# A change to a kernel

A Trainium2 kernel in raw Bass. Each change is traced through the code before it is run; then its result is given, and at the end why.

## The inputs

From the reference program:

~~~python
D_MODEL = 1024
BATCH = 1
SEQ = 256
DEPTH = 2
CHUNK = 64
N_META = 16
Q_BLOCK = 128
EPS = 1e-5
N_A_LAYERS = DEPTH // 2
N_B_LAYERS = DEPTH - N_A_LAYERS
DIFF_HEAD_DIM = 64
DIFF_HEADS = D_MODEL // (2 * DIFF_HEAD_DIM)
DIFF_V_DIM = 2 * DIFF_HEAD_DIM
ROPE_THETA = 500000.0
ROT_DIM = DIFF_HEAD_DIM // 4
MLA_HEADS = D_MODEL // 64
MLA_NOPE = 64
MLA_ROPE = 32
MLA_V = 64
Q_LORA = 3 * D_MODEL // 8
KV_LORA = D_MODEL // 4
MLA_ROPE_THETA = 10000.0
D_FF = 128 * ((8 * D_MODEL // 3 + 127) // 128)
CONV_W = 3
HEAD_DIM = 64
N_HEADS_A = D_MODEL // (2 * HEAD_DIM)
N_HEADS_B = D_MODEL // (2 * HEAD_DIM)
N_KV_B = N_HEADS_B // 4
N_HEADS_C = D_MODEL // HEAD_DIM
WINDOW_B = 128
DILATION_PAIRS = ((128, 1), (512, 4), (2048, 16))
BLOCK = 128
D_FF_2 = 4 * D_MODEL
EPS_2 = 1e-6
EVEN_IN_WIDTH = 3 * N_HEADS_A * HEAD_DIM + N_HEADS_B * HEAD_DIM + 2 * N_KV_B * HEAD_DIM
EVEN_MIX_WIDTH = (N_HEADS_A + N_HEADS_B) * HEAD_DIM
ODD_MIX_WIDTH = N_HEADS_C * HEAD_DIM
def setup_inputs(seed=0):
    out = dict(first_inputs(seed))
    for name, value in second_inputs(seed + 1).items():
        if name != "x":
            out[name + "_2"] = value
    return out
def setup_inputs(seed=0):
    import zlib
    import numpy as np
    out = dict(_drawn_inputs(seed))
    spreads = {}
    factors = {'a_sub_norm': 2.834,
     'kv_norm': 8.0,
     'kv_a_norm': 8.0,
     'b_attn_norm': 8.0,
     'b_q_a_norm': 8.0,
     'ffn_norm': 2.823,
     'ffn_conv_b': 8.0,
     'g_mix_2': 4.286,
     'a_q_gain_2': 8.0,
     'a_k_gain_2': 8.0,
     'b_q_gain_2': 8.0,
     'b_k_gain_2': 8.0,
     'c_q_gain_2': 8.0,
     'c_k_gain_2': 8.0,
     'b_sinks_2': 24.304}
    for name, (base, spread) in spreads.items():
        noise = np.random.default_rng([zlib.crc32(name.encode()), seed]).standard_normal(out[name].shape)
        drawn = base * np.exp(spread * noise) if base else spread * noise
        out[name] = __import__('jax').numpy.asarray(drawn.astype(out[name].dtype))
    for name, factor in factors.items():
        out[name] = (out[name] * factor).astype(out[name].dtype)
    return out
~~~

## The kernel

This version passes the check below. Parts that the changes do not touch are left out, as marked.

~~~python
from contextlib import ExitStack
import numpy as np
import concourse.bass as bass
from concourse import mybir
F32 = mybir.dt.float32
F32R = mybir.dt.float32r
ALU = mybir.AluOpType
ACT = mybir.ActivationFunctionType
AX = mybir.AxisListType
ds = bass.ds
P = 128
D = 1024
META = 16
SEQ = 256
T = META + SEQ
KC = D // P
# ... lines 17 to 43 left out
LINEARS = (
    ("a_in",     12, 1, 24,  8, 128,  256,    0, T,   "mix",   "A"),
# ... lines 46 to 78 left out
               + [(4, "v", m, 2, 512 * (m % 2)) for m in (4, 5, 0, 1, 2, 3)]
               + [(4 + g, k, g if k == "r" else 2 * g + m, kcs, at) for g in (1, 2, 3) for k, m, kcs, at in TWO_PAIRS])
LATENT_SIZES = (2048, 2048, 2048, 1664, 2048, 1664, 1664, 1664)
LIN_BANKS = {"a_in": ((0, 1, 2, 3, 5, 6), (0, 1)), "a_o": ((), (0, 1, 3, 4)),
             "e_in": ((0, 1, 6, 7), (0, 1)), "o_in": ((0, 1, 6, 3), (0, 1)),
             "b_in": ((0, 1, 2, 3, 4, 5) + (0, 1, 2) * 2, (0, 1)), "b_o": ((), (0, 1, 3, 4)),
# ... lines 85 to 91 stand in the diff
V_AT = (5, 6, 10, 12, 16, 18, 23, 25)
SUB_AT = (9, 11, 13, 17, 19, 21, 26, 28)
OUT_AT = (10, 12, 14, 18, 20, 22, 27, 29)
FIRST_AT = (0, 1, 6, 7)
PAIRS = 8
# ... lines 97 to 99 left out
def stages():
    made, sizes, turn, freed = {}, [], 0, {"A": 0, "D": 0, "G": HEAD}
    before = None
# ... lines 103 to 106 left out
        st.slot0, st.turn, st.before = len(sizes), turn, before
# ... lines 108 to 150 left out
def program(nc, tokens, weights, vecs, consts, even_bias, forget_w, out):
    ST, SIZES = stages()
    NSLOTS = len(SIZES)
    with ExitStack() as ctx:
        def sem(name):
            return ctx.enter_context(nc.semaphore(name))
        def sb(name, cols, dt=F32):
            return ctx.enter_context(nc.sbuf_tensor(name, [P, cols], dt))
# ... lines 159 to 182 left out
        both = sb("both", KC)
# ... lines 184 to 188 left out
        oA = overlay("A_", ("qk", 16 * T, F32), ("vT", 2 * T, F32), ("V", 2 * D, F32), ("Vm", D, F32), ("S", 4 * 416, F32),
# ... lines 190 to 195 left out
        oB = overlay("B_", ("k", 8 * T, F32), ("qn", 8 * T, F32), ("qr", 4 * T, F32), ("kr", T, F32), ("V", 2 * D, F32),
# ... lines 197 to 206 left out
        oE = overlay("E_", ("qk", 13 * SEQ, F32), ("V", 2 * 640, F32), *PAIR, ("bias", 16 * 384, F32), ("es", 16, F32), ("vT", SEQ, F32))
        oO = overlay("O_", ("qk", 16 * SEQ, F32), ("V", 2 * D, F32), *PAIR, ("fg", P, F32), ("fg_hi", P, F32R),
# ... lines 209 to 211 left out
        ps = ctx.enter_context(nc.psum_tensor("ps", [P, 8 * BANK], F32))
        def bank(b, lo=0, n=BANK, parts=slice(0, P)):
            return ps[parts, b * BANK + lo:b * BANK + lo + n]
        def c_(name, lo=0, n=None, parts=slice(0, P)):
            at = CST[name] + lo
# ... lines 217 to 233 left out
        mixed = sem("mixed")
# ... lines 235 to 272 left out
        x_rounded = sem("x_rounded")
# ... lines 274 to 287 left out
        x_rest = sem("x_rest")
# ... lines 289 to 305 left out
        freed = {"A": freedA, "D": freedD, "G": gated}
        def freed_by(st, turn):
# ... lines 308 to 310 left out
            if st.kind in ("mix", "latent"):
                by_d = turn in st.d_blocks
                e, n = "D" if by_d else "A", sum((s in st.d_blocks) == by_d for s in range(turn + 1))
# ... lines 314 to 335 left out
        def raw_x(x, gain, first, n, among=1, nth=0, of=None):
            p = Part()
            p.x, p.gain, p.first, p.n, p.among, p.nth = x, gain, first, n, among, nth
            if of is None:
                p.rounded, p.rest = take(x_rounded, KC * among), take(x_rest, KC * among)
            else:
                p.rounded, p.rest = of.rounded, of.rest
# ... lines 343 to 345 left out
        def split_x(chunks, x="x"):
            p = Part()
            p.x = x
            p.rounded, p.rest = take(x_rounded, chunks), take(x_rest, chunks)
# ... lines 350 to 354 left out
        def x_tile(p, which):
            return {"x": (x_hi, x_lo), "x2": (oX["x_hi"], oX["x_lo"])}[p.x][which]
        def heads(o, name, stage):
# ... lines 358 to 361 left out
            a.rdened, a.mixed, a.turned = take(rdened, PAIRS), take(mixed, PAIRS), take(turned, PAIRS)
# ... lines 363 to 365 left out
        def pairs(o, name, stage, vwidth):
# ... lines 367 to 369 left out
            a.end = MIX_AT[name][-1]
            a.scored, a.maxed, a.exped = take(scored, PAIRS), take(maxed, 4 * PAIRS), take(exped, 4 * PAIRS)
            a.rdened, a.mixed = take(rdened, PAIRS), take(mixed, PAIRS)
            a.pt_out, a.normed = take(pt_out, PAIRS), take(normed, PAIRS)
            if name == "B":
# ... lines 375 to 388 left out
        atA = heads(oA, "A", "a_in")
# ... lines 390 to 402 left out
        atB = pairs(oB, "B", "b_in", D)
# ... lines 404 to 412 left out
        atE = pairs(oE, "E", "e_in", 640)
        xE = split_x(KC, "x2")
# ... lines 415 to 418 left out
        atO = pairs(oO, "O", "o_in", D)
        xO = split_x(KC, "x2")
# ... lines 421 to 434 left out
        def unit_evicted(a, s):
            at = {0: (), 1: (0, 1)}.get(s, (s,))
            return [a.st.units.index(b) for b in at if b in a.st.units]
        def freed_d(st, s):
            return st.freed["D"] + st.d_blocks.index(s) + 1
        def unit_summed(a, s):
            later = range(2, 10) if a.name == "E" else (2,)
# ... lines 442 to 446 left out
        def q_of(a, n):
            return (8 + n if n < 4 else n - 4) if a.name == "E" else n
        def k_of(a, n):
            return (12 if n < 4 else n) if a.name == "E" else 8 + n
        def v_at(a, n, e):
            if a.name == "E":
                return 512 + 64 * e if n < 4 else 128 * (n - 4) + 64 * e
            return 128 * n + 64 * e
        def unit_of(a, block):
            return [qk_block(a, u) for u in range(a.n)].index(block)
        def v_blocks(a, n):
            at = v_at(a, n, 0)
            return max(i + 1 for i, q in enumerate([q for q in a.st.seq if q[1] == "v"])
# ... lines 460 to 465 stand in the diff
            out = []
            for j in range(st.slots):
                mine = [b for b, q in enumerate(st.seq) if q[0] == j]
                n = SIZES[st.slot0 + j + SPL]
                for half in range(2):
                    lo, hi = half * n // 2, (half + 1) * n // 2
                    users = [b for b in mine if lo < st.span[b][1] and hi > st.span[b][0]]
# ... lines 473 to 476 left out
        def from_x(p):
            return (lambda k, n: (x_tile(p, 0)[:, k * T:k * T + n], x_tile(p, 1)[:, k * T:k * T + n])), x_rest, \
                lambda k: p.rest + k + 1
        def from_raw(name):
            p = X[name]
            return (lambda k, n: (x_tile(p, 0)[:, k * T:k * T + n], x_tile(p, 1)[:, k * T:k * T + n])), x_rest, \
                lambda k: p.rest + raw_at(p, k)
# ... lines 484 to 486 left out
        src = {
# ... lines 488 to 493 left out
            "e_in": from_raw("mix0"), "e_o": from_x(xE),
# ... lines 495 to 497 left out
            "o_in": from_raw("mix1"), "f_o": from_x(xO),
        }
        SHUF = {"A": [(p + 8) % 16 if p < 16 else p for p in range(32)], "R": [(p + 16) % 32 for p in range(32)]}
        def freed_a(st, s):
            return st.freed["A"] + sum(b not in st.d_blocks for b in range(s + 1))
# ... lines 503 to 529 left out
        def _(sp):
            sp.dma_start(vec[:, 0:KC], vecs[:, 0:KC]).then_inc(gains_in, 16)
            def load(st, i, j):
# ... lines 533 to 539 left out
                if isinstance(i, int) and s == 0:
                    q = n // 4
                    sp.dma_start(raw[:, 0:2 * q], row[:, 0:2 * q]).then_inc(landed_first, 16)
                    for i, (lo, hi) in enumerate(((2, 4), (4, KC))):
                        sp.dma_start(h[:, lo * T:hi * T], tokens[:, lo * T:hi * T]).then_inc(tokens_in[i + 1], 16)
# ... lines 545 to 568 left out
        def _(pe):
            def passes(target, s, w_cols, xs, start, stop, parts=P):
                at = (s % SPL) * SLOT
                hi = w_hi[:, at + w_cols.start:at + w_cols.stop]
                lo = w_lo[:, at + w_cols.start:at + w_cols.stop]
                pe.matmul(target, hi, xs[0], start=start, stop=False)
                pe.matmul(target, hi, xs[1], start=False, stop=False)
                return pe.matmul(target, lo, xs[0], start=False, stop=stop)
            def slot(st, i, j, first):
# ... lines 578 to 591 left out
                for c, b in order:
# ... lines 593 to 615 left out
                    lo, n = 0, st.n
                    if st.kind == "gated" and b == 1 and st.layer == 1:
                        lo, n = META - st.first, SEQ
                    hi_x, lo_x = operand(kc, st.n)
                    xs = (hi_x[:, lo:lo + n], lo_x[:, lo:lo + n])
                    target = bank(bank_of(st, turn), 0, n, slice(0, st.mw))
                    w0 = c * st.width[j] + b * st.mw
                    mm = passes(target, s, slice(w0, w0 + st.mw), xs, kc == 0, kc == st.spg * st.kcs - 1)
                    if c == st.kcs - 1:
                        mm.then_inc(done, 1)
# ... lines 626 to 639 left out
            def mixed_part(st, s, c):
# ... lines 641 to 657 left out
                if kind == "qk":
                    mm = passes(bank(bank_of(st, s), 0, st.n), at, slice(w0, w1), x, c == 0, c == KC - 1)
                else:
# ... lines 661 to 664 left out
                    mm = pe.matmul(to, x[1], w_hi[:, at + w0:at + w1], start=False, stop=c == KC - 1)
                if c == KC - 1:
                    mm.then_inc(done, 1)
# ... lines 668 to 693 left out
            def latent_block(st, s, cs=None):
# ... lines 695 to 697 left out
                mm, last_half = None, None
                for c in range(kcs) if cs is None else cs:
# ... lines 700 to 722 left out
                    hi, lo = w_hi[:, at0 + w0:at0 + w0 + width], w_lo[:, at0 + w0:at0 + w0 + width]
                    if kind != "v":
                        mm = passes(to, slot_at, slice(w0, w0 + width), x, c == 0, c == kcs - 1)
# ... lines 726 to 735 left out
                    pe.matmul(to, x[0], lo, start=False, stop=False)
                    mm = pe.matmul(to, x[1], hi, start=False, stop=c == kcs - 1)
                if cs is None or kcs - 1 in cs:
                    mm.then_inc(done, 1)
            def latent_sum(b, blocks):
                pe.wait_ge(sq_made, blocks[-1] + 1)
                for m in blocks:
                    mm = pe.matmul(bank(b, 0, T), ones[:, :], oB["sq"][:, m * T:m * T + T], start=m == blocks[0], stop=m == blocks[-1])
                mm.then_inc(f_summed, 1)
# ... lines 745 to 756 left out
            def latent_scores(a, n):
# ... lines 758 to 771 left out
                for t, (col, nk) in enumerate(((0, 144), (144, T))):
# ... lines 773 to 777 left out
                    for e in range(2):
                        p, r = rope_rows_of(n, e), n // 2 * T
                        mm = pe.matmul(bank(3 + e, col, nk), oB["qr"][p, r + q0:r + q0 + P], oB["kr"][p, 0:nk],
                                       start=False, stop=True, tile_position=(p.start, 0))
                mm.then_inc(scored, 1)
            def latent_turn(a, n):
# ... lines 784 to 792 left out
                for e in range(2):
                    at = (n % 2 * 2 + e) * 416
                    for b, lo in enumerate((16, 160, 288)):
                        tr = pe.transpose(bank(5 + e, b * P, P), oB["S"][:, at + lo:at + lo + P], c_("ident", 0, P))
                tr.then_inc(turned, 1)
            def latent_mix(a, n):
# ... lines 799 to 804 left out
                if n:
                    pe.wait_ge(x_rest, xB.rest + n)
                vc = P * n
                for e in range(2):
                    at = 32 * (n // 2) + 4 * (n % 2) + 2 * e
                    pe.matmul(bank(7, 0, 2, slice(64 * e, 64 * e + 64)), oB["Vm"][0:META, vc + 64 * e:vc + 64 * e + 64],
                              oB["PTq"][0:META, at:at + 2], start=True, stop=True)
                for k, (lo, cols) in enumerate(((0, SEQ), (P, P))):
                    for e in range(2):
                        at = (n % 2 * 2 + e) * 384 + k * SEQ
                        pe.matmul(bank(7, 2 + lo, cols, slice(64 * e, 64 * e + 64)), oB["V"][:, k * D + vc + 64 * e:k * D + vc + 64 * e + 64],
                                  oB["PT"][:, at:at + cols], start=k == 0, stop=False)
                at = n % 2 * SEQ
                mm = pe.matmul(bank(7, 2, SEQ), oB["V3"][0:96, vc:vc + P], oB["PT3"][0:96, at:at + SEQ], start=False, stop=True)
                mm.then_inc(mixed, 1)
            def latent_steps(a, s):
                for n in pair_at(SCORES_AT, a, s):
                    latent_scores(a, n)
                for n in pair_at(TURN_AT, a, s):
                    latent_turn(a, n)
                for n in pair_at(MIX_AT, a, s):
# ... lines 826 to 841 left out
            def out_head(st, a, steps):
                pieces = [(b, c) for b in range(4) for c in range(4)] + [(b, c) for c in range(4, 8) for b in range(4)]
                for i, (b, c) in enumerate(pieces):
                    mm = out_part(st, a, b, c)
                    if a.name == "A" and (b, c) == (3, 3):
                        mm.then_inc(slot0_read, 1)
                    if i in PLACES[a.name]:
                        steps(PLACES[a.name].index(i))
                for half in range(2):
                    for b in range(4, 8):
                        for c in range(4 * half, 4 * half + 4):
                            mm = out_part(st, a, b, c)
                    if half == 0:
                        mm.then_inc(slot_read, 1)
            def out_part(st, a, k, c):
# ... lines 857 to 861 left out
                if c == 0:
# ... lines 863 to 865 left out
                    elif k < 4:
                        pe.wait_ge(maxed, a.maxed + 4 * PAIRS)
                        if a.name == "B":
                            pe.wait_ge(meta_scored, PAIRS)
                        if a.name == "A":
# ... lines 871 to 874 left out
                    pe.wait_ge(x_sem, x_at(c))
                mm = passes(bank(bank_of(st, k), 0, st.n), s, slice(w0, w0 + P), operand(c, st.n), c == 0, c == KC - 1)
                if c == KC - 1:
                    mm.then_inc(done, 1)
                return mm
# ... lines 880 to 889 stand in the diff
                if a.name == "E":
                    pe.wait_ge(second, 3)
                for t in range(2):
                    tr = pe.transpose(bank(2, 16 * t, 16), over_t[0:16, t * P:t * P + P],
                                      cst[0:16, CST["ident"]:CST["ident"] + 16])
                tr.then_inc(rcol_turned, 1)
            def head_sum(a, u):
# ... lines 897 to 902 left out
                if a.name == "E" and a.st.units[u] > 5:
# ... lines 904 to 914 left out
            def pair_scores(a, n):
# ... lines 916 to 918 left out
                elif a.name == "O":
                    pe.wait_ge(gate_d, 6)
                q, k = q_of(a, n) * SEQ, k_of(a, n) * SEQ
                for t, (col, nk) in enumerate(((0, P), (P, SEQ))):
                    for e in range(2):
                        p = slice(64 * e, 64 * e + 64)
                        mm = pe.matmul(bank(3 + e, col, nk), a.o["qk"][p, q + t * P:q + t * P + P], a.o["qk"][p, k:k + nk],
                                       start=True, stop=a.name == "E")
                    if a.name == "O":
                        for e in range(2):
                            p = slice(64 * e, 64 * e + 64)
                            mm = pe.matmul(bank(3 + e, col, nk), a.o["sel"][p, 2 * n + e:2 * n + e + 1].broadcast_to([64, P]),
                                           a.o["c2"][p, 0:nk], start=False, stop=True)
                mm.then_inc(scored, 1)
# ... lines 933 to 942 left out
                        tr = pe.transpose(bank(5 + e, b * P, P), a.o["S"][:, at + b * P:at + b * P + P], c_("ident", 0, P))
                    tr.then_inc(turned, 1)
            def pair_mix(a, n):
                pe.wait_ge(pt_out, a.pt_out + n + 1)
                pe.wait_ge(pt2_out, a.pt2_out + n + 1)
                if a.name == "E" and n < 4:
# ... lines 949 to 960 stand in the diff
                pe.wait_ge(ssq, n.ssq + n.chunks)
                if n.lned:
                    pe.wait_ge(lned, n.lned)
                pe.matmul(bank(4, 0, n.n), ones[:, :], acc[:, 0:n.n], start=True, stop=True).then_inc(summed, 1)
            def gain_sum():
                pe.wait_ge(finals, GAINED)
                pe.matmul(bank(5, 0, SEQ), ones[:, :], acc2[:, :], start=True, stop=True).then_inc(summed, 1)
            def forget_gate():
                pe.wait_ge(gate_d, 1)
                for c in range(KC):
                    x = src["o_in"][0](c, SEQ)
                    hi, lo = oO["fg_hi"][:, c * 16:c * 16 + 16], oO["fg_lo"][:, c * 16:c * 16 + 16]
# ... lines 973 to 975 left out
                    mm = pe.matmul(to, lo, x[0], start=False, stop=c == KC - 1)
                mm.then_inc(fg_done, 1)
# ... lines 978 to 992 left out
            def first_sums():
                for c in range(4):
                    pe.wait_ge(first_added, c // 2 + 1)
                    mm = pe.matmul(bank(4, 0, T), ones[:, :], oA["sq"][:, c * T:c * T + T], start=c == 0, stop=c == 3)
                mm.then_inc(summed, 1)
            def turn_first_rstd(a):
                pe.wait_ge(rstd_made, N["a_attn"].rstd + 1)
                pe.wait_ge(consts_first, 16)
                for i, (lo, n) in enumerate(((META, P), (META + P, P), (0, META))):
                    tr = pe.transpose(bank(7, 16 * i, 16, slice(0, n)), rstd[0:16, lo:lo + n], cst[0:16, CST["ident"]:CST["ident"] + 16])
                tr.then_inc(rcol_turned, 1)
            def head_scores(a, u):
# ... lines 1005 to 1015 left out
                for t, (col, nk) in enumerate(((0, 144), (144, T))):
                    for m in range(2):
                        p, q0 = slice(64 * m, 64 * m + 64), q + META + t * P
                        mm = pe.matmul(bank(3 + m, col, nk), oA["qk"][p, q0:q0 + P], oA["qk"][p, k:k + nk], start=True, stop=True)
                mm.then_inc(scored, 1)
# ... lines 1021 to 1033 left out
            def head_mix(a, u):
# ... lines 1035 to 1041 left out
                vc, pt, pm = u * P, u % 2 * 384, u % 2 * SEQ
                pe.matmul(bank(7, 0, META), oA["Vm"][0:META, vc:vc + P], oA["PTq"][0:META, 32 * u:32 * u + META], start=True, stop=True)
                pe.matmul(bank(7, META, SEQ), oA["V"][:, vc:vc + P], oA["PT"][:, pt:pt + SEQ], start=True, stop=False)
                pe.matmul(bank(7, META + P, P), oA["V"][:, D + vc:D + vc + P], oA["PT"][:, pt + SEQ:pt + 384], start=False, stop=False)
                pe.matmul(bank(7, META, SEQ), oA["V3"][0:80, vc:vc + P], oA["PT3"][0:80, pm:pm + SEQ], start=False, stop=True)\
                  .then_inc(mixed, 1)
# ... lines 1048 to 1053 left out
            def values_turn(a, u):
# ... lines 1055 to 1063 left out
                for col, lo, n in ((0, META, P), (P, META + P, P), (2 * P, 0, META)):
                    tr = pe.transpose(bank(2, col, P, slice(0, n)), oA["vT"][:, at + lo:at + lo + n], c_("ident", 0, P))
                tr.then_inc(v_turned, 1)
            def head_steps(a, s):
                for u in pair_at(SCORES_AT, a, s):
                    head_scores(a, u)
                for u in pair_at(TURN_AT, a, s):
                    head_turn(a, u)
                for u in pair_at(MIX_AT, a, s):
# ... lines 1073 to 1099 left out
            mixed_stage(ST["e_in"], atE, xE, ST["e_o"], N["final"])
            linear(ST["up0"])
            linear(ST["down0"])
            mixed_stage(ST["o_in"], atO, xO, ST["f_o"], N["mix1"])
# ... lines 1104 to 1106 left out
        def _(act):
# ... lines 1108 to 1114 left out
            def first_quarter(q):
                n = SIZES[0] // 4
                act.wait_ge(landed_first if q < 2 else landed[0], 16)
                act.activation(w_hi[:, q * n:(q + 1) * n], raw[:, q * n:(q + 1) * n], ACT.Copy).then_inc(hi_made if q % 2 else first_hi, 1)
            def part(s0, half, n=None):
# ... lines 1120 to 1122 left out
                act.activation(w_hi[:, to + a:to + b], raw[:, fr + a:fr + b], ACT.Copy).then_inc(hi_made, 1)
# ... lines 1124 to 1127 left out
            def slot(st, i, j):
# ... lines 1129 to 1162 left out
                if st.kind == "relu2":
                    for k in ks:
                        ge(act, gated, i, pb, st.gated + k + 1)
                        act.activation(oG["g_hi"][:, ds(i * (pb * SEQ) + k * SEQ, SEQ)], oG["gate"][:, (k % 2) * SEQ:(k % 2 + 1) * SEQ],
                                       ACT.Copy).then_inc(g_rounded, 1)
# ... lines 1168 to 1179 left out
            def gated_hi(st, i, j):
                n = T if st.layer == 0 else SEQ
                ge(act, gated, i, 4, st.gated + j + 1)
                act.activation(oF["g_hi"][:, ds(i * (4 * T) + j * T, n)], oF["gate"][:, (j % 2) * T:(j % 2) * T + n],
                               ACT.Copy).then_inc(g_rounded, 1)
            def raw_hi(p, st, i, k):
                ge(act, freedD, i, 2 * st.step, st.freed["D"] + (k + 1) * st.step)
                act.activation(x_tile(p, 0)[:, ds(i * (2 * T) + k * T, p.n)], h[:, ds(i * (2 * T) + k * T + p.first, p.n)],
                               ACT.Copy, scale=gain_of(p, i, k)).then_inc(x_rounded, 1)
# ... lines 1189 to 1197 left out
            def mixed_stage(st, a, x, n):
                for s in range(1, a.end + 1):
                    if s == 1:
                        norm_rstd(n)
                        if a.name == "O":
                            forget_weights()
                        refill(st, 0)
                        if a.name == "E":
                            second_rstd()
                    if s == 2 and a.name == "O":
                        turned_rstd(a)
                    if a.name == "O":
                        forget_step(s)
                    for u in unit_summed(a, s)[:1]:
# ... lines 1212 to 1217 stand in the diff
                        head_square(a, u)
                    if s == 1 and a.name == "E":
# ... lines 1220 to 1227 stand in the diff
                        act.wait_ge(bv_turned, 1)
                        act.activation(oE["V"][:, :].rearrange("p (t c) -> p t c", t=2)[:, :, 512:640],
                                       bank(2, 0, SEQ).rearrange("p (t c) -> p t c", t=2), ACT.Copy).then_inc(bv_out, 1)
                    if s == a.last + 2:
                        for half in range(2):
                            whole(st.slot0 + st.slots + 2, half)
                    if s <= a.last:
                        refill(st, s)
            def out_stage(st):
# ... lines 1237 to 1241 left out
                for k in range(8):
                    if k == 4:
                        act.wait_ge(slot_read, 1 + OUTS.index(st.name))
# ... lines 1245 to 1254 left out
            def latent_stage(st, a, x):
                for s in range(1, a.end + 1):
# ... lines 1257 to 1265 left out
                    if s == 10:
                        act.wait_ge(f_turned, 1)
                        for to, i, by in ((oB["rk"], 0, 1.0), (oB["rq"], 1, -(96 ** -0.5))):
                            act.activation(to[:, 0:3].unsqueeze(2), bank(6, 48 * i, 48).rearrange("p (t c) -> p t c", t=3)[:, :, 0:1],
                                           ACT.Copy, scale=by).then_inc(f_stored, 1)
                        act.activation(oB["rk"][0:32, 4:6].unsqueeze(2),
                                       bank(6, 96, 32, slice(0, 32)).rearrange("p (q c) -> p q c", q=2)[:, :, 0:1],
                                       ACT.Copy).then_inc(f_stored, 1)
                    if s <= a.last and st.seq[s][1] in "nrv" and s not in st.d_blocks:
                        latent_store(st, s)
                    for n in pair_at(TURN_AT, a, s):
                        latent_pt(a, n)
                    for n in pair_at(MIX_AT, a, s):
                        act.wait_ge(mixed, a.mixed + n + 1)
                        act.activation(xpair(n, T)[0][:, 0:2 + SEQ], bank(7, 0, 2 + SEQ), ACT.Copy).then_inc(x_rounded, 1)
                    for n in pair_at(EXP_AT, a, s):
# ... lines 1282 to 1287 left out
            def latent_split(st, s):
# ... lines 1289 to 1291 left out
                act.activation(c_tile(s)[0], src_ps, ACT.Copy, scale=c_gain(s)).then_inc(latent_hi, 1)
# ... lines 1293 to 1298 left out
            def latent_store(st, s):
# ... lines 1300 to 1302 left out
                if kind == "n":
                    act.activation(oB["qn"][:, m * T:m * T + T], bank(b, 0, T), ACT.Copy).then_inc(freedA, 1)
                if kind == "r":
                    if m:
                        act.wait_ge(q_roped, m)
                    act.activation(oB["tmp"][:, (m + 1) % 2 * T:((m + 1) % 2 + 1) * T], bank(b, 0, T), ACT.Copy).then_inc(freedA, 1)
                if kind == "v":
                    act.wait_ge(f_stored, 1)
                    t, at = m // 2, m % 2 * 512
                    if t < 2:
                        act.activation(oB["V"][:, t * D + at:t * D + at + 512], bank(b), ACT.Copy, scale=oB["rk"][:, t:t + 1])\
                           .then_inc(freedA, 1)
                    else:
                        act.wait_ge(f_stored, 3)
                        for q in range(2):
                            act.activation(heads_half(oB["Vm2"], at, q), heads_half(ps, b * BANK, q), ACT.Copy,
                                           scale=oB["rk"][0:32, 4 + q:5 + q]).then_inc(vm2_made, 1)
                        act.activation(oB["Vm"][0:META, at:at + 512], bank(b, 0, 512, slice(0, META)), ACT.Copy,
                                       scale=oB["rk"][0:META, 2:3]).then_inc(freedA, 1)
            def latent_pt(a, n):
                act.wait_ge(turned, a.turned + n + 1)
                if n >= 2:
                    act.wait_ge(mixed, a.mixed + n - 1)
                m = n % 2 * SEQ
                act.activation(oB["PT3"][0:32, m:m + SEQ], bank(2, 0, SEQ, slice(0, 32)), ACT.Copy).then_inc(ptm_hi, 1)
                for e in range(2):
                    at = (n % 2 * 2 + e) * 384
                    op = act.activation(oB["PT"][:, at:at + 384], bank(5 + e, 0, 384), ACT.Copy)
# ... lines 1331 to 1359 left out
            def forget_weights():
                act.wait_ge(fg_in, 16)
                act.activation(oO["fg_hi"][:, :], oO["fg"][:, :], ACT.Copy).then_inc(gate_a, 1)
                act.activation(oO["sel"][:, :], c_("sel", 0, 16), ACT.Copy).then_inc(gate_a, 1)
            def forget_step(s):
# ... lines 1365 to 1369 left out
                if s == 6:
                    act.wait_ge(summed_up, 1)
                    act.activation(oO["c2"][:, :], bank(7, 0, SEQ), ACT.Copy, scale=-8.0).then_inc(gate_a, 1)
            def turned_rstd(a):
                act.wait_ge(rcol_turned, a.rcol_turned + 1)
                act.activation(a.o["rcol"][:, 0:2].unsqueeze(2),
                               bank(2, 0, 32).rearrange("p (t c) -> p t c", t=2)[:, :, 0:1],
                               ACT.Copy).then_inc(rcol_made, 1)
# ... lines 1378 to 1395 left out
            def pair_v(a, s):
                j, _, lo, t = a.st.seq[s]
# ... lines 1398 to 1400 left out
                act.activation(a.o["V"][:, t * a.vwidth + lo:t * a.vwidth + lo + w], bank(bank_of(a.st, s), 0, w), ACT.Copy,
                               scale=a.o["rcol"][:, t:t + 1]).then_inc(freedA, 1)
            def pair_pt(a, n):
                act.wait_ge(turned, a.turned + 2 * n + 2)
                if n >= 2:
                    act.wait_ge(mixed, a.mixed + n - 1)
                at = (n % 2 * 2 + 1) * 384
                act.activation(a.o["PT"][:, at:at + 384], bank(6, 0, 384), ACT.Copy).then_inc(pt2_out, 1)
            def pair_probs(a, n):
# ... lines 1410 to 1412 left out
                        act.wait_ge(maxed, a.maxed + 4 * n + 2 * e + t + 1)
                        view = a.o["S"][:, at:at + nk]
                        act.activation(view, view, ACT.Exp, scale=-1.0, bias=nmax[:, k:k + 1],
                                       accum_out=den[:, k:k + 1]).then_inc(exped, 1)
                if a.name == "E" and n < 4:
                    act.wait_ge(sunk, n + 1)
# ... lines 1419 to 1426 stand in the diff
                               bias=eps[:, n.eps:n.eps + 1]).then_inc(lned, 1)
                act.wait_ge(lned, n.lned + 1)
                act.activation(n.over[:, 0:n.n], ln_v[:, 0:n.n], ACT.Exp, scale=-0.5).then_inc(rstd_made, 1)
            def heads_stage(st, a, x):
                for s in range(a.end + 1):
                    if s == 2:
# ... lines 1433 to 1438 left out
                    if s == 3:
                        act.wait_ge(rcol_turned, a.rcol_turned + 1)
                        act.activation(oA["rcol"][:, 0:2].unsqueeze(2),
                                       bank(7, 0, 32).rearrange("p (t c) -> p t c", t=2)[:, :, 0:1], ACT.Copy)
                        act.activation(oA["rcol"][0:META, 2:3], bank(7, 32, 1, slice(0, META)), ACT.Copy).then_inc(rcol_made, 1)
# ... lines 1444 to 1447 left out
                    for u in pair_at(TURN_AT, a, s):
                        act.wait_ge(turned, a.turned + u + 1)
                        if u >= 2:
                            act.wait_ge(mixed, a.mixed + u - 1)
                        if u == 0:
                            act.wait_ge(gaps_clear, 1)
                        for to in (oA["PTm"][0:META], oA["PT3"][0:META], oA["PT3"][64:64 + META]):
                            act.activation(to[:, u % 2 * SEQ:u % 2 * SEQ + SEQ], bank(6, 0, SEQ, slice(0, META)), ACT.Copy).then_inc(pt3_out, 1)
                        act.activation(oA["PT"][:, u % 2 * 384:u % 2 * 384 + 384], bank(5, 0, 384), ACT.Copy).then_inc(pt_out, 1)
                    for u in pair_at(EXP_AT, a, s):
                        first_probs(a, u)
                    for u in pair_at(MIX_AT, a, s):
                        act.wait_ge(mixed, a.mixed + u + 1)
# ... lines 1461 to 1469 left out
                    for u in range(PAIRS):
                        if OUT_AT[u] == s:
                            act.wait_ge(y_made, u + 1)
                            act.activation(x_tile(x, 0)[:, u * T:u * T + T], oA["y"][:, u % 2 * T:u % 2 * T + T], ACT.Copy)\
                               .then_inc(x_rounded, 1)
# ... lines 1475 to 1478 left out
            def first_store(a, s):
# ... lines 1480 to 1489 left out
                act.activation(to, bank(bank_of(a.st, s), 0, T), ACT.Copy).then_inc(freedA, 1)
            def values_out(a, u):
# ... lines 1492 to 1495 left out
                for to in (oA["Vm"][0:META], oA["V3"][0:META], oA["V3"][32:32 + META]):
                    act.activation(to[:, u * P:u * P + P], bank(2, 2 * P, P, slice(0, META)), ACT.Copy,
                                   scale=oA["rcol"][0:META, 2:3]).then_inc(v3_out, 1)
                for t in range(2):
                    op = act.activation(oA["V"][:, t * D + u * P:t * D + u * P + P], bank(2, t * P, P), ACT.Copy,
# ... lines 1501 to 1529 left out
            for c in range(KC):
                if c in (0, 2, 4):
                    act.wait_ge(tokens_in[c // 2], 16)
                act.activation(x_hi[:, c * T:c * T + T], hcol(c, 0, T), ACT.Copy, scale=gain_of(p, 0, c)).then_inc(x_rounded, 1)
                if c in FIRST_AT:
                    first_quarter(FIRST_AT.index(c))
# ... lines 1536 to 1555 left out
            act.activation(heads_r[:, :], c_("heads", 0, P), ACT.Copy).then_inc(heads_made, 1)
            mixed_stage(ST["e_in"], atE, xE, N["final"])
# ... lines 1558 to 1561 left out
            mixed_stage(ST["o_in"], atO, xO, N["mix1"])
# ... lines 1563 to 1567 left out
        def _(dve):
# ... lines 1569 to 1642 left out
            def raw_lo(p, i, k):
                ge(dve, x_rounded, i, 2 * p.among, p.rounded + raw_at(p, k))
                cols = ds(i * (2 * T) + k * T, p.n)
                dve.scalar_tensor_tensor(x_tile(p, 1)[:, cols], h[:, ds(i * (2 * T) + k * T + p.first, p.n)], gain_of(p, i, k),
                                         x_tile(p, 0)[:, cols].bitcast(F32), ALU.mult, ALU.subtract).then_inc(x_rest, 1)
            def gated_a(st, i, j):
                lo = 2 if st.layer == 0 else 0
# ... lines 1650 to 1755 left out
            def latent_stage(st, a, x):
                for s in range(1, a.end + 1):
# ... lines 1758 to 1785 left out
                        dve.tensor_scalar(oB["V"][:, D + 512:2 * D], bank(bank_of(st, s)), oB["rk"][:, 1:2], None, ALU.mult)\
# ... lines 1787 to 1822 left out
                    for n in pair_at(TURN_AT, a, s):
                        dve.wait_ge(turned, a.turned + n + 1)
                        if n >= 2:
                            dve.wait_ge(mixed, a.mixed + n - 1)
# ... lines 1827 to 1831 left out
                    for n in pair_at(MIX_AT, a, s):
                        dve.wait_ge(x_rounded, x.rounded + n + 1)
                        hi, lo = xpair(n, T)
                        dve.tensor_tensor(lo[:, 0:2 + SEQ], bank(7, 0, 2 + SEQ), hi[:, 0:2 + SEQ].bitcast(F32), ALU.subtract).then_inc(x_rest, 1)
# ... lines 1836 to 1842 left out
            def latent_rest(st, s):
                hi, lo = c_tile(s)
# ... lines 1845 to 1869 left out
                        dve.tensor_tensor_reduce(oB["S"][:, at:at + nk], bank(3 + e, col, nk), c_("mask1", col, nk), -1.0, BIG,
                                                 ALU.add, ALU.min, nmax[:, k:k + 1]).then_inc(maxed, 1)
# ... lines 1872 to 1977 left out
            def head_scale(a, u):
# ... lines 1979 to 1981 left out
                dve.scalar_tensor_tensor(view, view, v_("e_qk" if a.name == "E" else "f_qk", m),
                                         a.o["nrs"][:, (u % 2) * SEQ:(u % 2 + 1) * SEQ], ALU.mult, ALU.mult).then_inc(qk_done, 1)
            def pair_maxima(a, n):
# ... lines 1985 to 1987 left out
                if a.name == "E" and n % 2 == 0:
                    dve.wait_ge(bias_in[n // 2], 16)
                for e in range(2):
                    for t, (col, nk) in enumerate(((0, P), (P, SEQ))):
                        at, k = (n % 2 * 2 + e) * 384 + col, 4 * n + 2 * t + e
                        if a.name == "E":
# ... lines 1994 to 1997 left out
                        if a.name == "E" and n < 4:
                            start = lam_t[:, 40 + n + 4 * e:41 + n + 4 * e]
                        dve.tensor_tensor_reduce(a.o["S"][:, at:at + nk], bank(3 + e, col, nk), table, -(64 ** -0.5), start,
                                                 ALU.add, ALU.min, nmax[:, k:k + 1]).then_inc(maxed, 1)
                if a.name == "E" and n < 4:
# ... lines 2003 to 2005 left out
            def pair_pt(a, n):
                dve.wait_ge(turned, a.turned + 2 * n + 1)
                if n >= 2:
                    dve.wait_ge(mixed, a.mixed + n - 1)
                at = n % 2 * 2 * 384
                dve.tensor_copy(a.o["PT"][:, at:at + 384], bank(5, 0, 384)).then_inc(pt_out, 1)
            def pair_norm(a, n):
                k = slice(4 * n, 4 * n + 4)
                dve.wait_ge(exped, a.exped + 4 * (n + 1))
                if a.name == "E" and n < 4:
# ... lines 2016 to 2018 left out
                dve.reciprocal(rden[:, k], den[:, k]).then_inc(rdened, 1)
                dve.wait_ge(rdened, a.rdened + n + 1)
                for e in range(2):
                    for t, (col, nk) in enumerate(((0, P), (P, SEQ))):
                        view = a.o["S"][:, (n % 2 * 2 + e) * 384 + col:(n % 2 * 2 + e) * 384 + col + nk]
# ... lines 2024 to 2031 stand in the diff
                dve.tensor_tensor(oG["rsq"][:, :], rstd[:, 0:SEQ], rstd[:, 0:SEQ], ALU.mult).then_inc(rsq_made, 1)
                dve.wait_ge(rsq_made, 1 if n is N["mlp0"] else 2)
            def heads_stage(st, a, x):
                for s in range(1, a.end + 2):
                    if s == 1:
# ... lines 2037 to 2049 left out
                    for u in pair_at(NORM_AT, a, s):
                        first_norm(a, u)
                    for u in range(PAIRS):
                        if OUT_AT[u] + 1 == s:
                            dve.wait_ge(x_rounded, x.rounded + u + 1)
                            dve.tensor_tensor(x_tile(x, 1)[:, u * T:u * T + T], oA["y"][:, u % 2 * T:u % 2 * T + T],
                                              x_tile(x, 0)[:, u * T:u * T + T].bitcast(F32), ALU.subtract).then_inc(x_rest, 1)
# ... lines 2057 to 2065 left out
                    for u in pair_at(SCORES_AT, a, s):
                        first_maxima(a, u)
                    if not (s in NORM_AT["A"] and s in [a_block(1, u) for u in range(1, PAIRS)]):
                        outputs(s)
            def outputs(s):
                for u in range(PAIRS):
                    if SUB_AT[u] == s:
                        dve.wait_ge(a_rsed, u + 1)
                        if u >= 2:
                            dve.wait_ge(x_rounded, xA.rounded + u - 1)
                        dve.scalar_tensor_tensor(oA["y"][:, u % 2 * T:u % 2 * T + T], bank(7, 0, T), lam[:, 6:7],
                                                 oA["rs"][:, u % 2 * T:u % 2 * T + T], ALU.mult, ALU.mult).then_inc(y_made, 1)
            def first_rope(a, u, s):
# ... lines 2079 to 2086 left out
                dve.stream_shuffle(shuf, tmp, SHUF["A"]).then_inc(a_rope, 1)
                dve.tensor_tensor(both_of(rot), both_of(tmp), table("cosr"), ALU.mult).then_inc(a_rope, 1)
                if s in NORM_AT["A"]:
# ... lines 2090 to 2104 left out
                        dve.tensor_tensor_reduce(oA["S"][:, at:at + nk], bank(3 + m, col, nk), c_("mask1", col, nk), -(64 ** -0.5), BIG,
                                                 ALU.add, ALU.min, nmax[:, k:k + 1]).then_inc(maxed, 1)
# ... lines 2107 to 2166 left out
            for c in range(KC):
# ... lines 2168 to 2170 left out
                if c in FIRST_AT:
                    first_quarter(FIRST_AT.index(c))
# ... lines 2173 to 2182 left out
            mixed_stage(ST["e_in"], atE, xE)
# ... lines 2184 to 2267 left out
def pack_weights(w):
    ST, SIZES = stages()
    packed = np.zeros((len(SIZES), P, SLOT), np.float32)
    for st in ST.values():
        m = w[st.name]
        for j in range(st.slots):
# ... lines 2274 to 2280 left out
            if st.kind == "mix":
# ... lines 2282 to 2285 left out
                else:
                    lo = w[st.name + "_v"][:, entry[1]:entry[1] + entry[2]]
# ... lines 2288 to 2291 left out
            lo = block * st.per * st.mw
# ... lines 2293 to 2344 left out
    both = lambda m: np.concatenate([m[:P, :P], m[P:]], axis=1)
# ... lines 2346 to 2412 left out
~~~

## The check

Each version is built for the chip and then run in the instruction-level simulator with its race detector on. The run must end, and the outputs must be finite and agree with the reference within bounds. A version can fail by a data race, a semaphore race, a deadlock, NaN or inf, wrong values, a read of memory that it has not written, or a refusal by the build. The simulator fills memory that was never written with NaN and refuses most reads of bytes that still belong to an earlier tile. The race detector takes semaphore waits and drains, with what follows from them, as order. Queue order serves between TensorE's matmuls and transposes, except in the row-tile case below; on another engine it does not order a compute instruction's write after an earlier compute instruction's read, whatever the distance. It also counts as data races, when nothing orders them, two engines on one PSUM bank and 32-partition quadrant, reads included; two matmuls from different row tiles of one tiling mode into one bank and quadrant; and two Pool instructions in which different Q7 cores both read or both write the same 16 partitions, the cores being counted from each operand's start partition. A wait on an engine's compute instruction covers its earlier compute instructions. Most reads of SBUF or PSUM bytes last written under another tensor's name are refused, padding included.

## Change 1, to the kernel above

~~~diff
--- before.py
+++ after.py
@@ -85,7 +85,7 @@
              "e_o": ((), (0, 1, 3, 4)), "f_o": ((), (0, 1, 3, 4))}
 SCORES_AT = {"A": (5, 7, 9, 13, 15, 17, 21, 23), "B": (12, 14, 21, 23, 26, 28, 31, 32), "E": (5, 7, 9, 10, 12, 14, 16, 17), "O": (7, 9, 11, 13, 15, 19, 21, 23)}
 TURN_AT = {"A": (7, 9, 11, 15, 17, 19, 23, 26), "B": (15, 19, 24, 27, 29, 31, 33, 35), "E": (7, 9, 11, 12, 14, 16, 18, 19), "O": (9, 11, 13, 15, 17, 21, 24, 25)}
-MIX_AT = {"A": (8, 10, 12, 16, 18, 20, 25, 27), "B": (19, 21, 27, 29, 32, 33, 35, 36), "E": (9, 11, 13, 14, 16, 18, 19, 20), "O": (11, 13, 15, 17, 19, 23, 25, 26)}
+MIX_AT = {"A": (8, 10, 12, 16, 18, 20, 25, 27), "B": (19, 21, 27, 29, 32, 33, 35, 36), "E": (11, 11, 14, 14, 18, 18, 19, 20), "O": (13, 13, 17, 17, 23, 23, 25, 26)}
 EXP_AT = {"A": (6, 8, 10, 14, 16, 18, 22, 24), "B": (13, 16, 22, 24, 27, 29, 31, 32)}
 NORM_AT = {"A": (7, 9, 11, 15, 17, 19, 23, 25), "B": (14, 17, 22, 25, 28, 30, 32, 33)}
 PLACES = {"A": (3, 7, 11, 15, 19, 23, 27), "B": (3, 7, 11, 15, 19, 23, 27), "E": (7, 15, 21), "O": (7, 15, 21)}
@@ -460,6 +460,10 @@
                        if q[2] <= at < q[2] + a.st.width[q[0]])
         def pair_at(where, a, s):
             return [n for n, at in enumerate(where[a.name]) if at == s]
+        def mixed_first(a, n):
+            return MIX_AT[a.name].index(MIX_AT[a.name][n])
+        def mixed_last(a, n):
+            return pair_at(MIX_AT, a, MIX_AT[a.name][n])[-1]
         def out_slot(k, c):
             return k // 4 * 2 + c // 4, (k % 4 * 4 + c % 4) * P
         def refills(st, s):
@@ -880,10 +884,10 @@
             def pair_steps(a, s):
                 for n in pair_at(SCORES_AT, a, s):
                     pair_scores(a, n)
+                for n in pair_at(MIX_AT, a, s):
+                    pair_mix(a, n)
                 for n in pair_at(TURN_AT, a, s):
                     pair_turn(a, n)
-                for n in pair_at(MIX_AT, a, s):
-                    pair_mix(a, n)
             def turn_rstd(a):
                 over_t = over(a.st.name)
                 pe.wait_ge(rstd_made, N[SCALED_BY[a.st.name]].rstd + 1)
@@ -949,12 +953,12 @@
                     pe.wait_ge(bv_out, 1)
                 else:
                     pe.wait_ge(freedA, a.st.freed["A"] + v_blocks(a, n))
-                if n:
+                if n and n == mixed_first(a, n):
                     pe.wait_ge(x_rest, (xE if a.name == "E" else xO).rest + n)
                 for k, (lo, cols) in enumerate(((0, SEQ), (P, P))):
                     for e in range(2):
                         at, vc = (n % 2 * 2 + e) * 384 + k * SEQ, k * a.vwidth + v_at(a, n, e)
-                        mm = pe.matmul(bank(7, lo, cols, slice(64 * e, 64 * e + 64)), a.o["V"][:, vc:vc + 64],
+                        mm = pe.matmul(bank(7, n % 2 * SEQ + lo, cols, slice(64 * e, 64 * e + 64)), a.o["V"][:, vc:vc + 64],
                                        a.o["PT"][:, at:at + cols], start=k == 0, stop=k == 1)
                 mm.then_inc(mixed, 1)
             def norm_sum(n):
@@ -1212,6 +1216,8 @@
                         head_rstd(a, u)
                     if s <= a.last and st.seq[s][1] == "v":
                         pair_v(a, s)
+                    for k in pair_at(MIX_AT, a, s):
+                        pair_hi(a, x, k)
                     for k in pair_at(TURN_AT, a, s):
                         pair_pt(a, k)
                     for u in unit_evicted(a, s) if s <= a.last else []:
@@ -1220,8 +1226,6 @@
                         turned_rstd(a)
                     for u in unit_summed(a, s)[1:]:
                         head_rstd(a, u)
-                    for k in pair_at(MIX_AT, a, s):
-                        pair_hi(a, x, k)
                     for k in pair_at(SCORES_AT, a, s):
                         pair_probs(a, k)
                     if a.name == "E" and s == 6:
@@ -1419,8 +1423,8 @@
                     es = oE["es"][:, 4 * n:4 * n + 4]
                     act.activation(es, es, ACT.Exp).then_inc(es_made, 1)
             def pair_hi(a, x, n):
-                act.wait_ge(mixed, a.mixed + n + 1)
-                act.activation(x_tile(x, 0)[:, n * T:n * T + SEQ], bank(7, 0, SEQ), ACT.Copy).then_inc(x_rounded, 1)
+                act.wait_ge(mixed, a.mixed + mixed_last(a, n) + 1)
+                act.activation(x_tile(x, 0)[:, n * T:n * T + SEQ], bank(7, n % 2 * SEQ, SEQ), ACT.Copy).then_inc(x_rounded, 1)
             def norm_rstd(n):
                 act.wait_ge(summed, n.summed + 1)
                 act.activation(ln_v[:, 0:n.n], bank(4, 0, n.n), ACT.Ln, scale=1.0 / n.dim,
@@ -2024,8 +2028,8 @@
                         op = dve.tensor_scalar(view, view, rden[:, 4 * n + 2 * t + e:4 * n + 2 * t + e + 1], None, ALU.mult)
                 op.then_inc(normed, 1)
             def pair_lo(a, x, n):
-                dve.wait_ge(x_rounded, x.rounded + n + 1)
-                dve.tensor_tensor(x_tile(x, 1)[:, n * T:n * T + SEQ], bank(7, 0, SEQ),
+                dve.wait_ge(x_rounded, x.rounded + mixed_last(a, n) + 1)
+                dve.tensor_tensor(x_tile(x, 1)[:, n * T:n * T + SEQ], bank(7, n % 2 * SEQ, SEQ),
                                   x_tile(x, 0)[:, n * T:n * T + SEQ].bitcast(F32), ALU.subtract).then_inc(x_rest, 1)
             def mlp_scale(n):
                 dve.wait_ge(rstd_made, n.rstd + 1)
~~~

### Trace

1. The diff, hunk by hunk.
- Hunk 1: `MIX_AT` "E" becomes (11, 11, 14, 14, 18, 18, 19, 20) and "O" becomes (13, 13, 17, 17, 23, 23, 25, 26). Pairs 0/1, 2/3 and 4/5 share a step; pairs 6 and 7 stay single.
- Hunk 2: new helpers `mixed_first` and `mixed_last`.
- Hunk 3: in TensorE `pair_steps`, `pair_mix` moves ahead of `pair_turn`. This touches `turned`, `mixed`, `pt_out`, `pt2_out` and banks 5, 6, 7.
- Hunk 4: the `x_rest` wait stays only for the first pair of a group, and the target becomes `bank(7, n % 2 * SEQ + lo, cols, ...)`.
- Hunks 5 and 6: on ScalarE, `pair_hi` moves ahead of `pair_pt`.
- Hunks 7 and 8: `pair_hi` waits `mixed` at `mixed_last + 1`; `pair_lo` waits `x_rounded` at `mixed_last + 1`. Both read `bank(7, n % 2 * SEQ, SEQ)`.

2. Helper values, for both E and O. `mixed_first` for n = 0..7 gives 0, 0, 2, 2, 4, 4, 6, 7. `mixed_last` gives 1, 1, 3, 3, 5, 5, 6, 7. `a.end = MIX_AT[name][-1]` remains 20 and 26, so the step loops keep their length.

3. Shapes in bank 7. An even pair writes columns 0..256 (k=0) and 128..256 (k=1). An odd pair writes 256..512 and 384..512. The highest column is 512 fp32, exactly one 2 KiB bank. Partitions are 0..64 for e=0 and 64..128 for e=1. The readers stay ScalarE and VectorE with one PSUM input each, which is legal. Each reader's columns are written by the k=0 matmuls of its own pair.

4. Does pair 1's `start=True` spoil pair 0's sum? The Trainium skill, page "PSUM — Partial Sum Buffer", states that a first matmul clears the written bits of the whole bank on its quadrants but not the data, and that matmuls complete in program order. Pair 0 issues k=0 e=0, k=0 e=1, k=1 e=0, k=1 e=1, so both accumulations are finished before pair 1 starts. e=0 and e=1 use different quadrants. Pair 1's start clears bits, sets them on 256..512, and k=1 adds on 384..512. Pair 0's data survives and only engine reads follow, so the values hold.

5. Does TensorE wait on its own future? `pair_mix(n)` waits `pt_out` and `pt2_out` at n+1, which need `pair_turn(n)` issued earlier. With mix ahead of turn, this needs TURN[n] < MIX[n] strictly. E: 7<11, 9<11, 11<14, 12<14, 14<18, 16<18, 18<19, 19<20. O: 9<13, 11<13, 13<17, 15<17, 17<23, 21<23, 24<25, 25<26. All sixteen hold.

6. `pair_pt(n)` on both engines waits `mixed >= a.mixed + n - 1`, that is mix n−2, which protects the `PT` slot `n % 2`. E, MIX[n−2] against TURN[n] for n = 2..7: 11≤11, 11≤12, 14≤14, 14≤16, 18≤18, 18≤19. O: 13≤13, 13≤15, 17≤17, 17≤21, 23≤24, 23≤25. In the equal cases the mix is issued before the turn on TensorE. At E step 11 TensorE runs mix 0, mix 1, turn 2. ScalarE runs hi 0, hi 1 (both waiting `mixed` ≥ 2), then pt 2. Mixes 0 and 1 need only the pt of steps 7 and 9, which come earlier in each queue. `pair_turn`'s waits (lines 933 to 942) are left out; any wait on pt of n−1 would refer to an earlier step.

7. Is the `freedA` wait in `pair_mix` met in time? No MIX value moves earlier: E 9→11, 13→14, 16→18; O 11→13, 15→17, 19→23; the rest are unchanged. Within a step the mix now precedes only the turn. On ScalarE `pair_hi` comes after `pair_v(a, s)`, so the V eviction of the same step is not stuck behind the `mixed` wait. `bv_out` is made at step 6, before step 11. Evictions placed after `pair_hi` in ScalarE's step (`unit_evicted`, `head_rstd`, `pair_probs`) are not among `pair_mix`'s printed waits.

8. Bank 7, TensorE against readers. Group 0/1: hi 0 waits `mixed` ≥ 2, so both writes are complete before any read. lo 0 waits `x_rounded` ≥ 2, so both ScalarE reads are complete before VectorE reads, and the two engines do not overlap on the bank. Group 2/3: mix 2 waits `x_rest` ≥ rest+2, covering lo 0 and lo 1 and, through them, hi 0 and hi 1. Mix 3 has no wait but follows mix 2 on TensorE. Mix 4 waits rest+4. Mix 6 waits rest+6. Mix 7 has `mixed_first` 7 and waits rest+7, which covers lo 6 although the columns differ. hi 2 waits `mixed` ≥ 4, ordered behind lo 1 via mix 2. hi 7 waits `mixed` ≥ 8, behind lo 6 via mix 7. Every pairing has a semaphore chain.

9. VectorE order. Its `mixed_stage` for E and O is left out, so where `pair_lo` sits against `pair_pt`, `pair_norm` and `pair_maxima` in a step is not visible. From the printed waits: lo 0 at step 11 needs hi 1, which needs mixes 0 and 1, which need VectorE's pt 0 and pt 1 from steps 7 and 9. With hi moved ahead of ScalarE's pt 2, it does not depend on turn 2. If lo precedes pt 2 on VectorE, lo completes without turn 2; if it follows, pt 2 needs turn 2 and `mixed` ≥ 1, neither of which is shown to need lo. At E step 14 TensorE runs scores 5, mix 2, mix 3, turn 4, and mix 2 needs lo 1 from step 11. At step 19 mix 6 needs lo 5 from step 18 and pt 6 from step 18; pt 6 needs turn 6, issued at step 18 after mixes 4 and 5. No printed wait forms a cycle.

10. Other users of bank 7. In O, `forget_step` reads `bank(7, 0, SEQ)` at s == 6. `pair_scores` waits `gate_d` ≥ 6 in step 7, and the first mix is now at 13, later than before. Columns 256..512 are newly written; `LIN_BANKS["e_in"]` names bank 7 in its first tuple, (0, 1, 6, 7), for the early blocks. `bank_of` is left out. Collisions are counted per bank and quadrant, and the first mix moves from step 9 to 11 behind waits on pt 0, which ScalarE and VectorE issue at step 7, after their earlier work. A wait on an engine's compute instruction covers its earlier compute instructions.

11. Semaphore counts. `mixed`, `x_rounded` and `x_rest` each still receive eight increments per stage, from one engine, in order n = 0..7. The largest new waits, `a.mixed + 8` and `x.rounded + 8`, equal the stage totals. `out_part` waits `x_rest` at `rest + c + 1`. Chunks 0 to 3 are ready at E step 14 and O step 17; the steps after `a.last` are interleaved through `PLACES`, and lo 4 and lo 5 are at E 18 and O 23, where pair 5 already sat. `x_tile(x, ·)` is the overlay `oX`, and its writes move only later or earlier within one step.

12. Weighing. No printed line gives a race, a cycle, a wrong sum or an illegal operand. The riskiest new access is mix 3 (and mix 1, mix 5) writing bank 7 with no `x_rest` wait; it is closed by `pe.wait_ge(x_rest, ... .rest + n)` on the group's first mix and by `act.wait_ge(mixed, a.mixed + mixed_last(a, n) + 1)`. The remaining risk is a deadlock through the unprinted VectorE order and turn waits. The forecast is that this version passes.

Verdict before the run: it passes the check (chance of passing: 80 in 100).

### Result

The version passed the check. It also gave the right result on a Trainium2 chip.

## Why change 1 passed

A near version failed with a data race:

~~~text
PsumBankConflict: PSUM bank conflict (core 0): Activation READ(ps) and the earlier PE WRITE(ps) both use PSUM bank 7, partitions 0-31, and nothing orders them: the earlier instruction is PE instruction #5213 and engine Activation is only synchronized with PE instructions through #5210.
Prior Instruction I-5408 :  PE Matmult out=[dt.float32@ps_set+3968:[[4096, 64], [1, 128]]] in=[dt.float32@E_PT_set+1024:[[1536, 128], [1, 128]], dt.float32@E_V_set+1152:[[1280, 128], [1, 64]]] start_tensor_calc=False stop_tensor_calc=True tile_size=(128, 64) tile_position=(0, 0) 
[cut]
~~~

From that version to this one:

~~~diff
--- before.py
+++ after.py
@@ -461,4 +461,8 @@
         def pair_at(where, a, s):
             return [n for n, at in enumerate(where[a.name]) if at == s]
+        def mixed_first(a, n):
+            return MIX_AT[a.name].index(MIX_AT[a.name][n])
+        def mixed_last(a, n):
+            return pair_at(MIX_AT, a, MIX_AT[a.name][n])[-1]
         def out_slot(k, c):
             return k // 4 * 2 + c // 4, (k % 4 * 4 + c % 4) * P
@@ -950,6 +954,6 @@
                 else:
                     pe.wait_ge(freedA, a.st.freed["A"] + v_blocks(a, n))
-                if n >= 2:
-                    pe.wait_ge(x_rest, (xE if a.name == "E" else xO).rest + n - 1)
+                if n and n == mixed_first(a, n):
+                    pe.wait_ge(x_rest, (xE if a.name == "E" else xO).rest + n)
                 for k, (lo, cols) in enumerate(((0, SEQ), (P, P))):
                     for e in range(2):
@@ -1420,5 +1424,5 @@
                     act.activation(es, es, ACT.Exp).then_inc(es_made, 1)
             def pair_hi(a, x, n):
-                act.wait_ge(mixed, a.mixed + n + 1)
+                act.wait_ge(mixed, a.mixed + mixed_last(a, n) + 1)
                 act.activation(x_tile(x, 0)[:, n * T:n * T + SEQ], bank(7, n % 2 * SEQ, SEQ), ACT.Copy).then_inc(x_rounded, 1)
             def norm_rstd(n):
@@ -2025,5 +2029,5 @@
                 op.then_inc(normed, 1)
             def pair_lo(a, x, n):
-                dve.wait_ge(x_rounded, x.rounded + n + 1)
+                dve.wait_ge(x_rounded, x.rounded + mixed_last(a, n) + 1)
                 dve.tensor_tensor(x_tile(x, 1)[:, n * T:n * T + SEQ], bank(7, n % 2 * SEQ, SEQ),
                                   x_tile(x, 0)[:, n * T:n * T + SEQ].bitcast(F32), ALU.subtract).then_inc(x_rest, 1)
~~~

Two pairs now share PSUM bank 7, even pairs in columns 0..256 and odd pairs in 256..512. The deciding rule comes from the Trainium skill, page "PSUM — Partial Sum Buffer": two engines on one bank and quadrant collide even at disjoint columns, so the guard goes by bank, not by address.

The near version guarded by address. Its `pair_hi` waited `a.mixed + n + 1`, so ScalarE could read pair 0's half while TensorE still wrote pair 1's half. The message shows this: the prior matmul writes `ps_set+3968` = 7·512 + 384 (odd pair, k=1), reads `E_PT_set+1024` = 2·384 + 256 (e=0) and `E_V_set+1152` = 640 + 512 (n < 4). It is likely pair 1; pair 3 has the same offsets. Activation is synchronized only through #5210, three short of #5213, the third matmul after the previous pair's last. Message and page agree.

The original kernel had the same wait, but each mix after the first waited `x_rest` at `rest + n`, so no write followed until both readers finished. Here `act.wait_ge(mixed, a.mixed + mixed_last(a, n) + 1)` holds the read until the whole group is written. The matching `x_rounded` and `x_rest` waits separate VectorE from ScalarE and the next group from both; their removal alone was not run.

The trace in hindsight. Step 8 decided it: it guarded bank 7 as a whole, using `mixed` ≥ 2 for hi 0, the value of the `mixed_last` wait that the near version lacks. Step 11 closes with "only later or earlier within one step", which is loose, since only the earlier moves stay within one step: the writes for E pairs 0 and 4 move two steps (9→11, 16→18), as do O pairs 0 and 2 (11→13, 15→17), and O pair 4 moves four (19→23). Steps 6, 9 and 10 rested on left-out lines: the waits of `pair_turn`, VectorE's `mixed_stage`, and `bank_of`. The simulator pass settles the deadlock doubt and shows no race with bank 7's other users; the chip run gave the right result.

To carry over. When two results are packed into column halves of one PSUM bank and quadrant, check that each reader waits for the last matmul into that bank, or that the later matmuls wait for that reader, and that ScalarE, VectorE and the next writer are ordered per bank rather than per half.
